# A change to a kernel

A Trainium2 kernel in Tile for eight cores. Each change is traced through the code before it is run; then its result is given, and at the end why.

## The inputs

From the reference program:

~~~python
D_MODEL = 1024
BATCH = 1
SEQ = 1024
DEPTH = 1
GRID_W = 64
CTX_LEN = 256
CHUNK = 128
Q_BLOCK = 128
EPS = 1e-6
ROPE_THETA = 10000.0
N_MOD = 6
A_HEADS = 4
A_HEAD_DIM = 64
A_WIDTH = A_HEADS * A_HEAD_DIM
ATT_Q_HEADS = 8
ATT_KV_HEADS = 2
ATT_HEAD_DIM = 64
ATT_REP = ATT_Q_HEADS // ATT_KV_HEADS
ATT_WIDTH = ATT_Q_HEADS * ATT_HEAD_DIM
ATT_KV_WIDTH = ATT_KV_HEADS * ATT_HEAD_DIM
ATT_SCALE = ATT_HEAD_DIM ** -0.5
ROPE_AXIS_DIM = ATT_HEAD_DIM // 2
ROPE_AXIS_FREQS = ROPE_AXIS_DIM // 2
C_WIDTH = 256
D_MIX = A_WIDTH + ATT_WIDTH + C_WIDTH
D_FF = 2816
OFF_AU = 0
OFF_AV = OFF_AU + A_WIDTH
OFF_Q = OFF_AV + A_WIDTH
OFF_K = OFF_Q + ATT_WIDTH
OFF_V = OFF_K + ATT_KV_WIDTH
OFF_CB = OFF_V + ATT_KV_WIDTH
OFF_CC = OFF_CB + C_WIDTH
OFF_CH = OFF_CC + C_WIDTH
D_IN = OFF_CH + C_WIDTH
kernel_name = "hybrid_parallel_heads_diffusion_trunk"
_first_inputs = setup_float32
~~~

The reference program's inputs, by name, type and shape, before any split over the cores:

~~~text
x: bfloat16 [1, 1024, 1024]
c: bfloat16 [1, 1024]
ctx: bfloat16 [1, 256, 1024]
c_ctx: bfloat16 [1024]
w_mod: bfloat16 [1, 1024, 6144]
b_mod: bfloat16 [1, 6144]
norm1_g: bfloat16 [1, 1024]
w_in: bfloat16 [1, 1024, 2048]
q_norm_g: bfloat16 [1, 64]
k_norm_g: bfloat16 [1, 64]
gmlp_w: bfloat16 [1, 4, 128, 128]
gmlp_b: bfloat16 [1, 4, 128]
conv_c_w: bfloat16 [1, 3, 256]
w_out: bfloat16 [1, 1024, 1024]
norm2_g: bfloat16 [1, 1024]
ffn_up: bfloat16 [1, 1024, 5632]
ffn_conv_w: bfloat16 [1, 3, 5632]
ffn_down: bfloat16 [1, 2816, 1024]
final_g: bfloat16 [1024]
~~~

## The kernel

This version passes the check below. Parts that the changes do not touch are left out, as marked.

~~~python
import numpy as np
import ml_dtypes
from contextlib import ExitStack
from concourse import mybir, bass
from concourse.libnrt import PhysicalAddress, get_dma_mask_from_physical, logical_to_physical_core_id
BF = mybir.dt.bfloat16
F32 = mybir.dt.float32
ALU = mybir.AluOpType
AF = mybir.ActivationFunctionType
AX = mybir.AxisListType
PSUM = bass.MemoryType.PSUM
G8 = [list(range(8))]
EPS = 1e-6
DEPTH = 3
def input_shard_spec():
    return {}
def _tables():
    t = np.arange(1024)
    row, col = (t // 64).astype(np.float64), (t % 64).astype(np.float64)
    inv = 10000.0 ** (-2.0 * np.arange(16) / 32.0)
    ang = np.stack([row[:, None] * inv, col[:, None] * inv], axis=1)
    c, s = np.cos(ang), np.sin(ang)
    cf = np.stack([c, c], axis=2).reshape(1024, 64)
    sf = np.stack([-s, s], axis=2).reshape(1024, 64)
    return np.concatenate([cf, sf], axis=1).astype(np.float32)
def _masks():
    m = np.zeros((8, 18), np.float32)
    for r in range(8):
        if r > 0:
            m[r, r - 1] = 1.0
            m[r, 16] = 1.0
        if r < 7:
            m[r, 8 + r + 1] = 1.0
            m[r, 17] = 1.0
    return m
def kernel(tc, ins, outs):
# ... lines 37 to 39 left out
    rope_d = nc.inline_tensor(_tables(), name="rope_tab")
# ... lines 41 to 57 left out
    SYNC = mybir.DependencyInfo(mybir.DependencyClass.Sync, mybir.DependencyReason.DATA)
    def after(a, b):
        tc.add_manual_dep(a.ins, b.ins.name, SYNC, reason="order")
    es = ExitStack()
    with es:
        es.enter_context(tc.manual_schedule())
        wp = es.enter_context(tc.sbuf_pool(name="wp", bufs=1))
        cp = es.enter_context(tc.sbuf_pool(name="cp", bufs=1))
        er_cm = tc.sbuf_pool(name="er", bufs=1)
        er = er_cm.__enter__()
        ps1 = tc.tile_pool(name="ps1", bufs=1, space=PSUM)
        p1 = ps1.__enter__()
        win = wp.tile([128, 8, 2048], BF, name="win", offset=0)
        wm1 = wp.tile([128, 8, 256], BF, name="wm1", offset=32768)
        wm2 = wp.tile([128, 8, 512], BF, name="wm2", offset=36864)
        wout = wp.tile([128, 8, 1024], BF, name="wout", offset=45056)
        cx = [wp.tile([128, 1024], BF, name=f"cx{t}", offset=135168 + 2048 * t) for t in range(2)]
        cv = er.tile([128, 2, 8], BF, name="cv")
        xt = cp.tile([128, 1024], BF, name="xt")
        ident = cp.tile([128, 128], BF, name="ident")
        stream = []
        def wload(dst, src, hold=None):
            d = sp.dma_start(dst, src)
            if len(stream) >= DEPTH:
                after(d, stream[-DEPTH])
            if hold is not None:
                after(d, hold)
            stream.append(d)
# ... lines 86 to 89 left out
        r1 = er.tile([10, 128], BF, name="r1")
# ... lines 91 to 97 left out
        qg = cp.tile([128, 2, 64], BF, name="qg")
        pool.dma_start(qg[:, 0, :], ins["q_norm_g"][0:1, :].partition_broadcast(128))
        pool.dma_start(qg[:, 1, :], ins["k_norm_g"][0:1, :].partition_broadcast(128))
        rope = er.tile([128, 128], F32, name="rope")
        pool.dma_start(rope[:], rope_d[bass.ds(pid * 128, 128), :])
        mk = cp.tile([128, 18], F32, name="mk")
        pool.dma_start(mk[:], mask_d[bass.ds(pid, 1), :].partition_broadcast(128))
        r2 = er.tile([18, 128], BF, name="r2")
# ... lines 106 to 108 left out
        ones = cp.tile([128, 128], BF, name="ones")
        dve.memset(ones[:], 1.0)
        wz = cp.tile([128, 512], BF, name="wz")
        dve.memset(wz[:], 0.0)
        epsb = cp.tile([128, 1], F32, name="epsb")
        dve.memset(epsb[:], EPS)
        wps = p1.tile([128, 512], F32, name="wps")
        def warm(n, rhs=None):
            for _ in range(n):
                pe.matmul(wps[:], lhsT=ones[:], rhs=wz[:] if rhs is None else rhs, start=True, stop=True)
        def rsq(dst, src):
            act.activation(dst, src, AF.Ln, bias=epsb[0:src.shape[0], :])
            return act.activation(dst, dst, AF.Exp, scale=-0.5)
        th = er.tile([128, 2, 8], F32, name="th")
        dve.tensor_scalar(th[:], cv[:], -1.0, 80.0, ALU.mult, ALU.min)
        ssq = cp.tile([128, 4], F32, name="ssq")
        rs = cp.tile([128, 4], F32, name="rs")
        junk = cp.tile([128, 1024], BF, name="junk")
        sc = cp.tile([128, 2, 8], BF, name="sc")
# ... lines 128 to 136 left out
        r1t = cp.tile([128, 10], F32, name="r1t")
        g1n, bm1 = r1t[:, 0:8], r1t[:, 8:10]
        xn = wp.tile([128, 1024], BF, name="xn", offset=129536)
        cxn = [wp.tile([128, 1024], BF, name=f"cxn{t}", offset=139264 + 2048 * t) for t in range(2)]
        hT = er.tile([128, 8, 130], BF, name="hT")
        hcT = wp.tile([128, 8, 256], BF, name="hcT", offset=147456)
        xT = cp.tile([128, 8, 128], BF, name="xT")
        xnT = er.tile([128, 8, 128], BF, name="xnT")
        cxT = wp.tile([128, 8, 256], BF, name="cxT", offset=143360)
        def trans8(src, dsts, engs):
            for half in range(2):
                tp = p1.tile([128, 4, 128], BF, name="tp", tag="tp", bufs=4)
                for k in range(4):
                    kk = half * 4 + k
                    pe.transpose(tp[:, k, :], src[:, kk * 128:(kk + 1) * 128], ident[:])
                (act.copy if engs[half] else dve.tensor_copy)(dsts(half), tp[:])
        dve.tensor_scalar(cxn[0][:], cx[0][:], rs[:, 2:3], None, ALU.mult)
        r1p = p1.tile([128, 10], BF, name="r1p", tag="tp", bufs=4)
        pe.transpose(r1p[:], r1[:], ident[0:10, 0:10])
        dve.tensor_copy(r1t[:], r1p[:])
        gm = p1.tile([128, 2, 2], F32, name="gm", tag="pj", bufs=3)
# ... lines 158 to 160 left out
        m1 = cp.tile([128, 2, 2], F32, name="m1")
        M1 = cp.tile([128, 8, 2, 2], F32, name="M1")
        m1i = dve.tensor_tensor(m1[:], gm[:], bm1.unsqueeze(2).to_broadcast([128, 2, 2]), ALU.add)
        with tc.collective(replica_groups=G8, shared_outs=[M1[:]], sems=1) as cc:
            inc = cc.remote_dma_broadcast_einops(M1[:], m1[:], remote_sem=cc.sems[0], repeat="R p t v -> S p R t v")
            cc.wait_inc(cc.sems[0], inc, acquire=[M1[:]])
        dve.tensor_scalar(xn[:], xt[:], rs[:, 0:1], None, ALU.mult)
        warm(2)
        win_q = win[:, :, 512:1024]
        wload(cx[1][:], ctx_d[128:256, :], hold=m1i)
        for k in range(2):
            wload(win[:, k * 4:k * 4 + 4, 512:1024], win_v[:, k * 4:k * 4 + 4, 512:1024])
        wload(win[:, :, 256:512], win_v[:, :, 256:512])
        r3 = er.tile([44, 3, 128], BF, name="r3")
        pool.dma_start(r3[:], f_cw.rearrange("w (t p) -> t w p", p=128))
        trans8(xn, lambda h: xnT[:, h * 4:h * 4 + 4, :], (0, 0))
        cxp = []
        for half in range(2):
            tp = p1.tile([128, 4, 128], BF, name="tp", tag="tp", bufs=4)
            for k in range(4):
                kk = half * 4 + k
                pe.transpose(tp[:, k, :], cxn[0][:, kk * 128:(kk + 1) * 128], ident[:])
            cxp.append(tp)
        warm(1)
        M1v = M1[:].rearrange("p r t v -> p (r t) v")
        A1 = cp.tile([128, 8, 2], F32, name="A1")
        dve.scalar_tensor_tensor(A1[:], M1v[:, 8:16, :], 1.0, g1n.unsqueeze(2).to_broadcast([128, 8, 2]), ALU.add, ALU.mult)
        def modul(dst, src, k, v, on_act):
            if on_act:
                act.activation(dst, src, AF.Identity, scale=A1[:, k, v:v + 1], bias=M1v[:, k, v:v + 1])
            else:
                dve.tensor_scalar(dst, src, A1[:, k, v:v + 1], M1v[:, k, v:v + 1], ALU.mult, ALU.add)
        for k in range(8):
            modul(hT[:, k, 1:129], xnT[:, k, :], k, 0, k % 3 == 1)
        for half in range(2):
            act.copy(cxT[:, half * 4:half * 4 + 4, 0:128], cxp[half][:])
        rc = er.tile([128, 2, 2, 64], F32, name="rc")
        for i in (1, 0):
            s_ = 0.125 if i == 0 else 1.0
            dve.scalar_tensor_tensor(rc[:, i, 0, :], rope[:, 0:64], s_, qg[:, i, :], ALU.mult, ALU.mult)
            gsw = qg[:, i, :].rearrange("p (a h f) -> p a h f", a=2, h=2)
            osw = rc[:, i, 1, :].rearrange("p (a h f) -> p a h f", a=2, h=2)
            rsw = rope[:, 64:128].rearrange("p (a h f) -> p a h f", a=2, h=2)
            for hh in range(2):
                dve.scalar_tensor_tensor(osw[:, :, hh, :], rsw[:, :, hh, :], s_, gsw[:, :, 1 - hh, :], ALU.mult, ALU.mult)
        act.activation(junk[:], cx[1][:], AF.Square, scale=1.0 / 32, accum_out=ssq[:, 3:4])
        kv = p1.tile([128, 256], F32, name="kv", tag="pj", bufs=3)
        for k in range(8):
            pe.matmul(kv[:], lhsT=hT[:, k, 1:129], rhs=win[:, k, 1024:1280], start=(k == 0), stop=(k == 7))
        kvs = cp.tile([128, 272], BF, name="kvs")
        KV = cp.tile([128, 8, 272], BF, name="KV")
        for e in range(2):
            pool.tensor_copy(kvs[:, 256 + 8 * e:264 + 8 * e], hT[:, :, 1 + 127 * e])
        def rope_pre(e, dst, src, b_, nh, i):
            av_ = dst.rearrange("p (h d) -> p h d", d=64)
            s3 = src.rearrange("p (h d) -> p h d", d=64)
            e.tensor_tensor(av_, s3, rc[:, i, 0, :].unsqueeze(1).to_broadcast([128, nh, 64]), ALU.mult)
            s5 = src.rearrange("p (h a t f) -> p h a t f", a=2, t=2, f=16)
            b5 = b_.rearrange("p (h a t f) -> p h a t f", a=2, t=2, f=16)
            r4 = rc[:, i, 1, :].rearrange("p (a t f) -> p a t f", a=2, t=2)
            for t in range(2):
                e.tensor_tensor(b5[:, :, :, t, :], s5[:, :, :, 1 - t, :],
                                r4[:, :, t, :].unsqueeze(1).to_broadcast([128, nh, 2, 16]), ALU.mult)
            return e.tensor_tensor(dst, dst, b_, ALU.add)
        s1 = er.tile([128, 16], F32, name="s1")
        kvf = er.tile([128, 256], F32, name="kvf")
        act.copy(kvf[:], kv[:])
        for g in range(2):
            act.activation(junk[:, g * 64:g * 64 + 64], kvf[:, g * 64:g * 64 + 64], AF.Square, scale=0.125, accum_out=s1[:, 12 + g:13 + g])
        pool.tensor_copy(kvs[:, 128:256], kvf[:, 128:256])
        xtp = []
        for half in range(2):
            tp = p1.tile([128, 4, 128], BF, name="tp", tag="tp", bufs=4)
            for k in range(4):
                kk = half * 4 + k
                pe.transpose(tp[:, k, :], xt[:, kk * 128:(kk + 1) * 128], ident[:])
            xtp.append(tp)
        kn = er.tile([128, 128], F32, name="kn")
        kr = er.tile([128, 128], BF, name="kr")
        rb = er.tile([128, 512], F32, name="rb")
        rope_pre(dve, kn[:], kvf[:, 0:128], rb[:, 0:128], 2, 1)
        rsq(s1[:, 12:14], s1[:, 12:14])
        rsq(rs[:, 3:4], ssq[:, 3:4])
        dve.tensor_tensor(kr[:].rearrange("p (h d) -> p h d", d=64), kn[:].rearrange("p (h d) -> p h d", d=64),
                          s1[:, 12:14].unsqueeze(2).to_broadcast([128, 2, 64]), ALU.mult)
        warm(4)
        rp = p1.tile([128, 150], BF, name="rp", tag="tp", bufs=4)
# ... lines 248 to 251 left out
        tk = p1.tile([128, 128], BF, name="tk", tag="tp", bufs=4)
        pe.transpose(tk[:], kr[:], ident[:])
        kvi = dve.tensor_copy(kvs[:, 0:128], tk[:])
        dve.tensor_scalar(cxn[1][:], cx[1][:], rs[:, 3:4], None, ALU.mult)
        with tc.collective(replica_groups=G8, shared_outs=[KV[:]], sems=1) as cc:
            inc = cc.remote_dma_broadcast_einops(KV[:], kvs[:], remote_sem=cc.sems[0], repeat="R p f -> S p R f")
            cc.wait_inc(cc.sems[0], inc, acquire=[KV[:]])
        gbr = cp.tile([4, 128], BF, name="gbr")
        pool.dma_start(gbr[:], ins["gmlp_b"][0])
        selt = cp.tile([4, 2, 128], BF, name="selt")
        pool.dma_start(selt[:], sel_d[:, :, :])
        for c in (0, 1536, 1792, 1280):
            wload(win[:, :, c:c + 256], win_v[:, :, c:c + 256], hold=kvi if c == 0 else None)
        wm2_v = w_mod[:, bass.ds(pid * 512 + 2048, 512)].rearrange("(p j) n -> p j n", p=128)
        for h in range(2):
# ... lines 267 to 273 left out
        def load_up(i, hold=None):
            t = wp.tile([128, 8, 2, 256], BF, name=f"wup{i}", offset=45056 + 16384 + i * 8192)
            for a in range(2):
                wload(t[:, :, a, :], up_v[:, :, a, i * 256:(i + 1) * 256], hold=hold if a == 0 else None)
            wup.append(t)
        def load_dn(i):
            t = wp.tile([128, 2, 1024], BF, name=f"wdn{i}", offset=i * 4096)
            wload(t[:], dn_v[:, 2 * i:2 * i + 2, :])
            wdn.append(t)
        def halo(dst, src, tmp, red):
            for s in range(2):
                dve.tensor_tensor(tmp[:, s, :, :], src(s), mk[:, s * 8:(s + 1) * 8].unsqueeze(1).to_broadcast([128, 8, 8]), ALU.mult)
            dve.tensor_reduce(red, tmp, AX.X, ALU.add)
            dve.tensor_copy(dst[:, :, 0], red[:, 0, :])
            dve.tensor_copy(dst[:, :, 129], red[:, 1, :])
        ht_ = cp.tile([128, 2, 8, 8], F32, name="ht_")
        hr_ = cp.tile([128, 2, 8], F32, name="hr_")
        qf = er.tile([128, 512], F32, name="qf")
        qn = wp.tile([128, 512], F32, name="qn", offset=133120)
        qr = er.tile([128, 512], BF, name="qr")
        sq = er.tile([128, 512], F32, name="sq")
        qp = p1.tile([128, 512], F32, name="qp", tag="pj", bufs=3)
        def q_proj(ks):
            for k in ks:
                pe.matmul(qp[:].rearrange("p (j g d) -> p j g d", g=2, d=64), lhsT=hT[:, k, 1:129],
                          rhs=win_q[:, k, :].rearrange("p (g j d) -> p j g d", g=2, d=64), start=(k == 0), stop=(k == 7))
        for half in range(2):
            act.copy(xT[:, half * 4:half * 4 + 4, :], xtp[half][:])
        r2t = cp.tile([128, 18], F32, name="r2t")
        act.copy(r2t[:], r2p)
        bm2, g2n = r2t[:, 0:4], r2t[:, 4:12]
        ccw = r2t[:, 12:18].rearrange("p (w t) -> p w t", w=3)
        fcwf = cp.tile([128, 3, 44], F32, name="fcwf")
        act.copy(fcwf[:], r3p)
        q_proj(range(4))
        trans8(cxn[1], lambda h: cxT[:, h * 4:h * 4 + 4, 128:256], (0, 1))
        q_proj(range(4, 8))
        modul(hcT[:, 5, :], cxT[:, 5, :], 5, 1, True)
        for k in (0, 1, 2, 3, 4, 6, 7):
            modul(hcT[:, k, :], cxT[:, k, :], k, 1, False)
        for h in range(2):
            act.copy(qf[:, h * 256:h * 256 + 256], qp[:, h * 256:h * 256 + 256])
        act.activation(sq[:], qf[:], AF.Square, scale=0.125)
        rope_pre(pool, qn[:, 0:256], qf[:, 0:256], rb[:, 0:256], 4, 0)
        rope_pre(pool, qn[:, 256:512], qf[:, 256:512], rb[:, 256:512], 4, 0)
        gw = er.tile([128, 4, 128], BF, name="gw")
        pool.dma_start(gw[:], ins["gmlp_w"][0].rearrange("h p q -> p h q"))
        kvc = [p1.tile([128, 256], F32, name=f"kvc{t}", tag="pj", bufs=3) for t in range(2)]
        for k in range(8):
            for t in range(2):
                pe.matmul(kvc[t][:], lhsT=hcT[:, k, t * 128:(t + 1) * 128], rhs=win[:, k, 1024:1280], start=(k == 0), stop=(k == 7))
        QT = [cp.tile([128, 2, 128], BF, name=f"QT{i}") for i in range(2)]
        def q_norm(e, h):
            e.tensor_tensor(qr[:, h * 256:h * 256 + 256].rearrange("p (h d) -> p h d", d=64),
                            qn[:, h * 256:h * 256 + 256].rearrange("p (h d) -> p h d", d=64),
                            s1[:, h * 4:h * 4 + 4].unsqueeze(2).to_broadcast([128, 4, 64]), ALU.mult)
        def q_trans(tq, h):
            for j in range(2):
                pe.transpose(tq[:, j, :], qr[:, h * 256 + j * 128:h * 256 + j * 128 + 128], ident[:])
        KcT = cp.tile([128, 256], BF, name="KcT")
        Vc = cp.tile([128, 2, 128], BF, name="Vc")
        kcb = er.tile([128, 2, 2, 64], BF, name="kcb")
        kg = er.tile([128, 4, 64], F32, name="kg")
        mixT = cp.tile([128, 8, 128], BF, name="mixT")
        wsT = cp.tile([128, 4, 128], BF, name="wsT")
        def projT(dsts, c0, n):
            for t, d in enumerate(dsts):
                if d is None:
                    continue
                for k in range(8):
                    pe.matmul(d, lhsT=win[:, k, c0 + t * 128:c0 + (t + 1) * 128],
                              rhs=hT[:, k, 0:130] if n == 130 else hT[:, k, 1:129], start=(k == 0), stop=(k == 7))
        gg = er.tile([128, 512], F32, name="gg")
        sqc = er.tile([128, 4, 64], F32, name="sqc")
        dve.tensor_reduce(s1[:, 0:8], sq[:].rearrange("p (h d) -> p h d", d=64), AX.X, ALU.add)
        for t in range(2):
            act.activation(sqc[:, 2 * t:2 * t + 2, :], kvc[t][:, 0:128].rearrange("p (h d) -> p h d", d=64), AF.Square, scale=0.125)
        for t in range(2):
            act.copy(Vc[:, t, :], kvc[t][:, 128:256])
        rsq(s1[:, 0:8], s1[:, 0:8])
        dve.tensor_reduce(s1[:, 8:12], sqc[:], AX.X, ALU.add)
        for t in range(2):
            dve.tensor_tensor(kg[:, 2 * t:2 * t + 2, :], kvc[t][:, 0:128].rearrange("p (h d) -> p h d", d=64),
                              qg[:, 1, :].unsqueeze(1).to_broadcast([128, 2, 64]), ALU.mult)
        halo(hT[:], lambda s: KV[:, :, 264 - 8 * s:272 - 8 * s].rearrange("p r k -> p k r"), ht_[:], hr_[:])
        rsq(s1[:, 8:12], s1[:, 8:12])
        act.preload_act_table_set("gelu_apprx_tanh_and_others")
        avu = p1.tile([128, 512], F32, name="avu", tag="pj", bufs=3)
        for k in range(8):
            pe.matmul(avu[:, 0:256], lhsT=hT[:, k, 1:129], rhs=win[:, k, 256:512], start=(k == 0), stop=(k == 7))
        projT([avu[:, 256:384]], 0, 128)
        q_norm(dve, 0)
        q_norm(pool, 1)
        tk2 = p1.tile([128, 2, 128], BF, name="tk2", tag="tp", bufs=4)
        tq0 = p1.tile([128, 2, 128], BF, name="tq", tag="tp", bufs=4)
        q_trans(tq0, 0)
        dve.tensor_tensor(kcb[:].rearrange("p t g d -> p (t g) d"), kg[:], s1[:, 8:12].unsqueeze(2).to_broadcast([128, 4, 64]), ALU.mult)
        dve.tensor_copy(QT[0][:], tq0[:])
        projT([None, avu[:, 384:512]], 0, 128)
        for t in range(2):
            pe.transpose(tk2[:, t, :], kcb[:, t, :, :], ident[:])
        dve.tensor_copy(KcT[:], tk2[:].rearrange("p t n -> p (t n)"))
        act.activation(gg[:], avu[:], AF.Gelu_apprx_tanh)
        act.preload_act_table_set("natural_log_exp_and_others")
        cbs = cp.tile([128, 2, 128], F32, name="cbs")
        m2 = cp.tile([128, 4], F32, name="m2")
        M2 = cp.tile([128, 8, 4], F32, name="M2")
        M2v = M2[:].rearrange("p r t -> p (r t)")
        G1 = M2v[:, 0:8]
        B2 = M2v[:, 8:16]
        A2 = cp.tile([128, 8], F32, name="A2")
        g2r = xt[:].rearrange("p (f n) -> p f n", f=8)
        ps1.__exit__(None, None, None)
        for i in range(5):
            load_up(i)
            load_dn(i)
        ps2 = tc.tile_pool(name="ps2", bufs=1, space=PSUM, reuse_waits="tile")
        p2 = ps2.__enter__()
        SS = [p2.tile([128, 1536], F32, name=f"S{i}", offset=6144 * i) for i in range(2)]
        TT = [p2.tile([128, 512], F32, name=f"T{i}", offset=12288 + 2048 * i) for i in range(2)]
        Sb = [SS[i][:, 0:1280] for i in range(2)]
        pt0 = TT[0][:, 0:256].bitcast(BF).rearrange("p (t n) -> p t n", n=128)
        pt1 = TT[1][:, 0:384].bitcast(BF).rearrange("p (t n) -> p t n", n=128)
        Oa = TT[0][:, 256:512].rearrange("p (j g d) -> p j g d", g=2, d=64)
        Op = [Oa[:, j % 2, :, :] for j in range(4)]
        Pb = [wp.tile([128, 1280], BF, name=f"P{i}", offset=126976 + i * 2560) for i in range(2)]
        PTb = [wp.tile([128, 10, 128], BF, name=f"PT{i}", offset=135168 + i * 2560) for i in range(2)]
        sums = cp.tile([128, 8], F32, name="sums")
        nmx = cp.tile([128, 8], F32, name="nmx")
        rin = cp.tile([128, 8], F32, name="rin")
        Ob = cp.tile([128, 8, 64], BF, name="Ob")
        def scores(n):
            j, g = n // 2, n % 2
            pr = slice(g * 64, g * 64 + 64)
            S = Sb[n % 2]
            q_ = QT[j // 2][pr, j % 2, :]
            for r in range(2):
                pe.matmul(S[:, r * 512:(r + 1) * 512], lhsT=q_, rhs=KV[pr, r * 4:(r + 1) * 4, 0:128], start=True, stop=True)
            pe.matmul(S[:, 1024:1280], lhsT=q_, rhs=KcT[pr, :], start=True, stop=True)
        def rowmax(n):
            dve.tensor_reduce(nmx[:, n:n + 1], Sb[n % 2], AX.X, ALU.max, negate=True)
        def expo(n):
            act.activation(Pb[n % 2][:], Sb[n % 2], AF.Exp, bias=nmx[:, n:n + 1], accum_out=sums[:, n:n + 1])
        def transp(n):
            for t in range(10):
                pe.transpose(pt0[:, t, :] if t < 4 else pt1[:, t - 4, :], Pb[n % 2][:, t * 128:(t + 1) * 128], ident[:])
        def evac_a(n):
            act.copy(PTb[n % 2][:, 0:4, :], pt0)
        def evac_d(n):
            dve.tensor_copy(PTb[n % 2][:, 4:10, :], pt1)
        def pv(n):
            g = n % 2
            for t in range(10):
                rhs = KV[:, t, 128 + g * 64:192 + g * 64] if t < 8 else Vc[:, t - 8, g * 64:g * 64 + 64]
                pe.matmul(Op[n // 2][:, g, :], lhsT=PTb[n % 2][:, t, :], rhs=rhs, start=(t == 0), stop=(t == 9))
        Obv = Ob[:].rearrange("p (g j) d -> p j g d", g=2)
        def normo(j):
            dve.tensor_tensor(Obv[:, j:j + 2, :, :], Oa, rin[:, 2 * j:2 * j + 4].rearrange("p (j g) -> p j g", g=2).unsqueeze(3).to_broadcast([128, 2, 2, 64]), ALU.mult)
        mo = [None] * 8
        def mo_part(f, ks, first, last):
            for i, k in enumerate(ks):
                pe.matmul(mo[f][:, 0:128], lhsT=wout[:, k, f * 128:(f + 1) * 128], rhs=mixT[:, k, :],
                          start=(first and i == 0), stop=(last and i == len(ks) - 1))
        def o_trans(dst, hs):
            for i, t in enumerate(hs):
                pe.transpose(dst[:, i, :], Ob[:, 2 * t:2 * t + 2, :], ident[:])
        ug = gg[:, 256:512].rearrange("p (t n) -> p t n", t=2)
        vg = gg[:, 0:256].rearrange("p (h d) -> p h d", d=64)
        mu = cp.tile([128, 4], F32, name="mu")
        var = cp.tile([128, 4], F32, name="var")
        vsq = cp.tile([128, 4, 64], F32, name="vsq")
        vln = cp.tile([128, 4, 64], BF, name="vln")
        zz = cp.tile([128, 2, 130], F32, name="zz")
        ccs = cp.tile([128, 2, 130], F32, name="ccs")
        yy = cp.tile([128, 2, 128], F32, name="yy")
        y2 = vsq[:].rearrange("p h d -> p (h d)").rearrange("p (t n) -> p t n", t=2)
        def short_conv():
            for w in range(3):
                dst = yy[:] if w == 0 else y2
                pool.tensor_tensor(dst, zz[:, :, w:w + 128], ccw[:, w, :].unsqueeze(2).to_broadcast([128, 2, 128]), ALU.mult)
                if w:
                    pool.tensor_tensor(yy[:], yy[:], y2, ALU.add)
            pool.tensor_tensor(mixT[:, 6:8, :], cbs[:], yy[:], ALU.mult)
        scores(0)
        rowmax(0)
        scores(1)
        rowmax(1)
        expo(0)
        expo(1)
        slot = TT[1][:, 384:512]
        pcc = TT[0][:, 0:260].rearrange("p (t n) -> p t n", t=2)
        pch = TT[1][:, 0:260].rearrange("p (t n) -> p t n", t=2)
        tq1 = TT[0][:, 260:388].bitcast(BF).rearrange("p (t n) -> p t n", t=2)
        q_trans(tq1, 1)
        projT([pcc[:, t, :] for t in range(2)], 1536, 130)
        dve.tensor_copy(QT[1][:], tq1)
        dve.tensor_copy(ccs[:], pcc)
        projT([pch[:, t, :] for t in range(2)], 1792, 130)
        for _ in range(8):
            pe.matmul(TT[0][:, 388:512], lhsT=ones[:], rhs=wz[:, 0:124], start=True, stop=True)
        scores(2)
        dve.tensor_tensor(zz[:], pch, ccs[:], ALU.mult)
        rowmax(2)
        dve.tensor_reduce(mu[:], vg, AX.X, ALU.add)
        dve.tensor_scalar(mu[:], mu[:], 1.0 / 64, None, ALU.mult)
        pool.tensor_tensor(vg, vg, mu[:].unsqueeze(2).to_broadcast([128, 4, 64]), ALU.subtract)
        pool.tensor_tensor(vsq[:], vg, vg, ALU.mult)
        for n in range(8):
            if 0 < n < 6:
                scores(n + 2)
            if n > 0:
                pv(n - 1)
            transp(n)
            if n in (1, 2):
                projT([slot] if n == 1 else [None, slot], 1280, 128)
            elif n == 3:
                gm2 = TT[1][:, 384:388]
                for t in range(4):
                    for j in range(8):
                        pe.matmul(gm2[:, t:t + 1], lhsT=wm2[:, j, t * 128:(t + 1) * 128], rhs=sc[:, 0, j:j + 1], start=(j == 0), stop=(j == 7))
            elif n < 7:
                for _ in range((3, 0, 0, 0, 3, 4, 8)[n]):
                    pe.matmul(slot, lhsT=ones[:], rhs=wz[:, 0:128], start=True, stop=True)
            if 0 < n < 7:
                expo(n + 1)
            if 0 < n < 6:
                rowmax(n + 2)
            if n == 4:
                dve.reciprocal(rin[:, 0:4], sums[:, 0:4])
            evac_a(n)
            evac_d(n)
            if n == 7:
                dve.reciprocal(rin[:, 4:8], sums[:, 4:8])
            if n in (1, 2):
                dve.tensor_copy(cbs[:, n - 1, :], slot)
            if n == 3:
                dve.tensor_tensor(m2[:], gm2, bm2, ALU.add)
                with tc.collective(replica_groups=G8, shared_outs=[M2[:]], sems=1) as cc:
                    inc = cc.remote_dma_broadcast_einops(M2[:], m2[:], remote_sem=cc.sems[0], repeat="R p t -> S p R t")
                    cc.wait_inc(cc.sems[0], inc, acquire=[M2[:]])
            if n == 2:
                dve.tensor_reduce(var[:], vsq[:], AX.X, ALU.add)
                dve.tensor_scalar(var[:], var[:], 1.0 / 64, None, ALU.mult)
            if n == 3:
                rsq(var[:], var[:])
                pool.tensor_tensor(vln[:], vg, var[:].unsqueeze(2).to_broadcast([128, 4, 64]), ALU.mult)
                short_conv()
            if n == 4:
                normo(0)
            if n == 6:
                pool.tensor_copy(g2r, M2v[:, 24:32].unsqueeze(2).to_broadcast([128, 8, 128]))
                b2 = p2.tile([128, 512], F32, name="b2", offset=4096)
                to = b2[:, 0:128].bitcast(BF).rearrange("p (t n) -> p t n", t=2)
                mx = b2[:, 256:512].rearrange("p (t n) -> p t n", t=2)
                mo[1] = p2.tile([128, 512], F32, name="mo1", offset=2048)
                tw = mo[1][:, 256:512].bitcast(BF).rearrange("p (h n) -> p h n", h=4)
                o_trans(to, (0, 2))
                for h in range(4):
                    pe.transpose(tw[:, h, :], gw[:, h, :], ident[:])
                dve.tensor_copy(mixT[:, 2:5:2, :], to)
                act.copy(wsT[:], tw)
        for f in (0, 1, 3, 4, 5):
            if f != 1:
                mo[f] = p2.tile([128, 512], F32, name=f"mo{f}", offset=2048 * f)
            mo_part(f, (6, 7, 2, 4), True, False)
            if f == 0:
                for t in range(2):
                    for h in (2 * t, 2 * t + 1):
                        pe.matmul(mx[(h % 2) * 64:(h % 2) * 64 + 64, t, :], lhsT=vln[:, h, :], rhs=wsT[:, h, :], start=True, stop=False)
                    pe.matmul(mx[:, t, :], lhsT=selt[:, t, :], rhs=gbr[:], start=False, stop=True)
            if f == 1:
                pv(7)
        dve.tensor_tensor(mixT[:, 0:2, :], mx, ug, ALU.mult)
        normo(2)
        mo[2] = p2.tile([128, 512], F32, name="mo2", offset=4096)
        to2 = TT[1][:, 0:128].bitcast(BF).rearrange("p (t n) -> p t n", t=2)
        o_trans(to2, (1, 3))
        for f in (0, 1, 3, 4, 5):
            mo_part(f, (0, 1), False, False)
        mo_part(2, (6, 7, 2, 4, 0, 1), True, False)
        mo[6], mo[7] = mo[0], mo[1]
        dve.tensor_copy(mixT[:, 3:6:2, :], to2)
        dve.scalar_tensor_tensor(A2[:], M2v[:, 16:24], 1.0, g2n, ALU.add, ALU.mult)
        er_cm.__exit__(None, None, None)
        wk = es.enter_context(tc.sbuf_pool(name="wk", bufs=2, reuse_waits="tile"))
        lt = es.enter_context(tc.sbuf_pool(name="lt", bufs=1, reuse_waits="tile"))
        x1T = lt.tile([128, 8, 128], F32, name="x1T")
        x1b = KV[:].rearrange("p r f -> p (r f)")[:, 0:1024].rearrange("p (f n) -> p f n", f=8)
        sq2 = junk[:].rearrange("p (f n) -> p f n", f=8)
        u2 = lt.tile([128, 8, 128], F32, name="u2")
        msq = TT[0][:, 0:128]
        for f in range(8):
            mo_part(f, (3, 5) if f < 6 else (2, 3, 4, 5, 6, 7, 0, 1), f >= 6, True)
            dve.scalar_tensor_tensor(x1T[:, f, :], mo[f][:, 0:128], G1[:, f:f + 1], xT[:, f, :], ALU.mult, ALU.add)
            act.activation(sq2[:, f, :], x1T[:, f, :], AF.Square, scale=1.0 / 32)
            pool.tensor_copy(x1b[:, f, :], x1T[:, f, :])
        for f in range(8):
            pe.matmul(msq, lhsT=ones[:], rhs=sq2[:, f, :], start=(f == 0), stop=(f == 7))
        rr = ccs[:, 0, 0:128]
        rri = rsq(rr, msq)
        g2p = []
        for h in range(2):
            g2p.append(p2.tile([128, 512], F32, name=f"g2p{h}", offset=2048 * (4 + h)))
            for t in range(4):
                pe.matmul(g2p[h][:, t * 128:(t + 1) * 128], lhsT=g2r[:, h * 4 + t, :], rhs=ident[:], start=True, stop=True)
        tx = TT[1][:].bitcast(BF).rearrange("p (f n) -> p f n", n=128)
        for f in range(8):
            pe.transpose(tx[:, f, :], x1b[:, f, :], ident[:])
        x1 = lt.tile([128, 1024], BF, name="x1")
        g2b = lt.tile([128, 1024], F32, name="g2b")
        h2T = lt.tile([128, 8, 130], BF, name="h2T")
        hb = lt.tile([128, 2, 8], BF, name="hb")
        hf = lt.tile([128, 2, 8], F32, name="hf")
        HB = lt.tile([128, 8, 2, 8], BF, name="HB")
        for e in range(2):
            c = 127 * e
            dve.scalar_tensor_tensor(hf[:, e, :], x1T[:, :, c], rr[:, c:c + 1], A2[:], ALU.mult, ALU.mult)
        hbi = dve.tensor_tensor(hb[:], hf[:], B2.unsqueeze(1).to_broadcast([128, 2, 8]), ALU.add)
        with tc.collective(replica_groups=G8, shared_outs=[HB[:]], sems=1) as cc:
            inc = cc.remote_dma_broadcast_einops(HB[:], hb[:], remote_sem=cc.sems[0], repeat="R p e k -> S p R e k")
            cc.wait_inc(cc.sems[0], inc, acquire=[HB[:]])
        for k in range(8):
            dve.scalar_tensor_tensor(u2[:, k, :], x1T[:, k, :], A2[:, k:k + 1], rr, ALU.mult, ALU.mult)
            if k % 4 == 3:
                dve.tensor_scalar(h2T[:, k, 1:129], u2[:, k, :], B2[:, k:k + 1], None, ALU.add)
            else:
                act.activation(h2T[:, k, 1:129], u2[:, k, :], AF.Identity, bias=B2[:, k:k + 1])
        fg = lt.tile([128, 1024], BF, name="fg")
# ... lines 602 to 607 left out
        ps4 = tc.tile_pool(name="ps4", bufs=1, space=PSUM, reuse_waits="tile")
        p4 = ps4.__enter__()
        us = [p4.tile([128, 130], F32, name=f"u{i}", offset=2048 * i) for i in range(6)]
        dn = [p4.tile([128, 512], F32, name=f"dn{i}", offset=12288 + 2048 * i) for i in range(2)]
        gts = [None] * 22
        YOn = [wp.tile([128, 1024], BF, name=f"YOn{r}", offset=45056 + 2048 * r) for r in range(1, 4)]
        YOb = [wp.tile([128, 4, 512], BF, name=f"YOb{i}", offset=45056 + 8192 + 4096 * i) for i in range(2)]
# ... lines 615 to 617 left out
        def down(i):
            for n in range(2):
                pe.matmul(dn[n][:], lhsT=gts[i][:], rhs=wdn[i // 2][:, i % 2, n * 512:(n + 1) * 512], start=(i == 0), stop=(i == 21))
        def up(i, a, cols):
            wt = wup[i // 2]
            c0 = (i % 2) * 128
            for k in range(8):
                pe.matmul(us[(2 * i + a) % 6][:, cols], lhsT=wt[:, k, a, c0:c0 + 128], rhs=h2T[:, k, cols], start=(k == 0), stop=(k == 7))
        def conv(i, a):
            u_ = us[(2 * i + a) % 6]
            ti = a * 22 + i
            t1 = wk.tile([128, 128], F32, name="t1", tag=f"t1{a}", bufs=2)
            act.activation(t1[:], u_[:, 1:129], AF.Copy, scale=fcwf[:, 1, ti:ti + 1])
            t2 = wk.tile([128, 128], F32, name="t2", tag=f"t2{a}", bufs=2)
            dve.scalar_tensor_tensor(t2[:], u_[:, 0:128], fcwf[:, 0, ti:ti + 1], t1[:], ALU.mult, ALU.add)
            t3 = wk.tile([128, 128], F32, name="t3", tag=f"t3{a}", bufs=2)
            dve.scalar_tensor_tensor(t3[:], u_[:, 2:130], fcwf[:, 2, ti:ti + 1], t2[:], ALU.mult, ALU.add)
            return t3
        def fin(i, cvd):
            sg = wk.tile([128, 128], F32, name="sg", tag="sg", bufs=2)
            act.activation(sg[:], cvd[1][:], AF.Silu)
            gt = wk.tile([128, 128], BF, name="gt", tag="gt", bufs=5)
            (dve if i == 21 else pool).tensor_tensor(gt[:], sg[:], cvd[0][:], ALU.mult)
            gts[i] = gt
# ... lines 642 to 676 left out
        x2 = wp.tile([128, 1024], F32, name="x2", offset=61440)
        xg = wp.tile([128, 1024], F32, name="xg", offset=61440 + 4096)
        fs = cp.tile([128, 4], F32, name="fs")
        fr = lt.tile([128, 1], F32, name="fr")
        yo = wp.tile([128, 1024], BF, name="yo", offset=61440 + 8192)
# ... lines 682 to 701 left out
                def phys(r):
                    return logical_to_physical_core_id(arm.logical - rank + r, arm.node_id_4, trn_type="TRN2")
# ... lines 704 to 723 left out
~~~

## The check

Each version is built for the chip and then run in the instruction-level simulator with its race detector on. The run must end, and the outputs must be finite and agree with the reference within bounds. A version can fail by a data race, a semaphore race, a deadlock, NaN or inf, wrong values, a read of memory that it has not written, or a refusal by the build. The simulator fills memory that was never written with NaN and refuses most reads of bytes that still belong to an earlier tile. Tile gives a tile its slot at its first write; tiles of one tag take their slots in the order in which the code first writes them, while other ready work may be reordered; a deadlock over slots is found when the kernel is built.

## Change 1, to the kernel above

~~~diff
--- before.py
+++ after.py
@@ -192,10 +192,9 @@
                 dve.tensor_scalar(dst, src, A1[:, k, v:v + 1], M1v[:, k, v:v + 1], ALU.mult, ALU.add)
         for k in range(8):
             modul(hT[:, k, 1:129], xnT[:, k, :], k, 0, k % 3 == 1)
-        for half in range(2):
-            act.copy(cxT[:, half * 4:half * 4 + 4, 0:128], cxp[half][:])
+        act.copy(cxT[:, 0:4, 0:128], cxp[0][:])
         rc = er.tile([128, 2, 2, 64], F32, name="rc")
-        for i in (1, 0):
+        def rope_tab(i):
             s_ = 0.125 if i == 0 else 1.0
             dve.scalar_tensor_tensor(rc[:, i, 0, :], rope[:, 0:64], s_, qg[:, i, :], ALU.mult, ALU.mult)
             gsw = qg[:, i, :].rearrange("p (a h f) -> p a h f", a=2, h=2)
@@ -203,7 +202,8 @@
             rsw = rope[:, 64:128].rearrange("p (a h f) -> p a h f", a=2, h=2)
             for hh in range(2):
                 dve.scalar_tensor_tensor(osw[:, :, hh, :], rsw[:, :, hh, :], s_, gsw[:, :, 1 - hh, :], ALU.mult, ALU.mult)
-        act.activation(junk[:], cx[1][:], AF.Square, scale=1.0 / 32, accum_out=ssq[:, 3:4])
+        rope_tab(1)
+        dve.tensor_copy(cxT[:, 4:8, 0:128], cxp[1][:])
         kv = p1.tile([128, 256], F32, name="kv", tag="pj", bufs=3)
         for k in range(8):
             pe.matmul(kv[:], lhsT=hT[:, k, 1:129], rhs=win[:, k, 1024:1280], start=(k == 0), stop=(k == 7))
@@ -240,6 +240,7 @@
         rb = er.tile([128, 512], F32, name="rb")
         rope_pre(dve, kn[:], kvf[:, 0:128], rb[:, 0:128], 2, 1)
         rsq(s1[:, 12:14], s1[:, 12:14])
+        act.activation(junk[:], cx[1][:], AF.Square, scale=1.0 / 32, accum_out=ssq[:, 3:4])
         rsq(rs[:, 3:4], ssq[:, 3:4])
         dve.tensor_tensor(kr[:].rearrange("p (h d) -> p h d", d=64), kn[:].rearrange("p (h d) -> p h d", d=64),
                           s1[:, 12:14].unsqueeze(2).to_broadcast([128, 2, 64]), ALU.mult)
@@ -252,6 +253,8 @@
         tk = p1.tile([128, 128], BF, name="tk", tag="tp", bufs=4)
         pe.transpose(tk[:], kr[:], ident[:])
         kvi = dve.tensor_copy(kvs[:, 0:128], tk[:])
+        rope_tab(0)
+        dve.tensor_copy(xT[:, 4:8, :], xtp[1][:])
         dve.tensor_scalar(cxn[1][:], cx[1][:], rs[:, 3:4], None, ALU.mult)
         with tc.collective(replica_groups=G8, shared_outs=[KV[:]], sems=1) as cc:
             inc = cc.remote_dma_broadcast_einops(KV[:], kvs[:], remote_sem=cc.sems[0], repeat="R p f -> S p R f")
@@ -297,8 +300,7 @@
             for k in ks:
                 pe.matmul(qp[:].rearrange("p (j g d) -> p j g d", g=2, d=64), lhsT=hT[:, k, 1:129],
                           rhs=win_q[:, k, :].rearrange("p (g j d) -> p j g d", g=2, d=64), start=(k == 0), stop=(k == 7))
-        for half in range(2):
-            act.copy(xT[:, half * 4:half * 4 + 4, :], xtp[half][:])
+        act.copy(xT[:, 0:4, :], xtp[0][:])
         r2t = cp.tile([128, 18], F32, name="r2t")
         act.copy(r2t[:], r2p)
         bm2, g2n = r2t[:, 0:4], r2t[:, 4:12]
@@ -375,7 +377,6 @@
         dve.tensor_copy(KcT[:], tk2[:].rearrange("p t n -> p (t n)"))
         act.activation(gg[:], avu[:], AF.Gelu_apprx_tanh)
         act.preload_act_table_set("natural_log_exp_and_others")
-        cbs = cp.tile([128, 2, 128], F32, name="cbs")
         m2 = cp.tile([128, 4], F32, name="m2")
         M2 = cp.tile([128, 8, 4], F32, name="M2")
         M2v = M2[:].rearrange("p r t -> p (r t)")
@@ -395,7 +396,8 @@
         pt0 = TT[0][:, 0:256].bitcast(BF).rearrange("p (t n) -> p t n", n=128)
         pt1 = TT[1][:, 0:384].bitcast(BF).rearrange("p (t n) -> p t n", n=128)
         Oa = TT[0][:, 256:512].rearrange("p (j g d) -> p j g d", g=2, d=64)
-        Op = [Oa[:, j % 2, :, :] for j in range(4)]
+        Ob2 = TT[1][:, 384:512].rearrange("p (g d) -> p g d", d=64)
+        Op = [Oa[:, 0, :, :], Oa[:, 1, :, :], Ob2, Oa[:, 0, :, :]]
         Pb = [wp.tile([128, 1280], BF, name=f"P{i}", offset=126976 + i * 2560) for i in range(2)]
         PTb = [wp.tile([128, 10, 128], BF, name=f"PT{i}", offset=135168 + i * 2560) for i in range(2)]
         sums = cp.tile([128, 8], F32, name="sums")
@@ -427,8 +429,8 @@
                 rhs = KV[:, t, 128 + g * 64:192 + g * 64] if t < 8 else Vc[:, t - 8, g * 64:g * 64 + 64]
                 pe.matmul(Op[n // 2][:, g, :], lhsT=PTb[n % 2][:, t, :], rhs=rhs, start=(t == 0), stop=(t == 9))
         Obv = Ob[:].rearrange("p (g j) d -> p j g d", g=2)
-        def normo(j):
-            dve.tensor_tensor(Obv[:, j:j + 2, :, :], Oa, rin[:, 2 * j:2 * j + 4].rearrange("p (j g) -> p j g", g=2).unsqueeze(3).to_broadcast([128, 2, 2, 64]), ALU.mult)
+        def normo(j, src, c):
+            dve.tensor_tensor(Obv[:, j:j + c, :, :], src, rin[:, 2 * j:2 * j + 2 * c].rearrange("p (j g) -> p j g", g=2).unsqueeze(3).to_broadcast([128, c, 2, 64]), ALU.mult)
         mo = [None] * 8
         def mo_part(f, ks, first, last):
             for i, k in enumerate(ks):
@@ -446,14 +448,13 @@
         zz = cp.tile([128, 2, 130], F32, name="zz")
         ccs = cp.tile([128, 2, 130], F32, name="ccs")
         yy = cp.tile([128, 2, 128], F32, name="yy")
-        y2 = vsq[:].rearrange("p h d -> p (h d)").rearrange("p (t n) -> p t n", t=2)
+        y2 = rb[:, 0:256].rearrange("p (t n) -> p t n", t=2)
         def short_conv():
             for w in range(3):
                 dst = yy[:] if w == 0 else y2
                 pool.tensor_tensor(dst, zz[:, :, w:w + 128], ccw[:, w, :].unsqueeze(2).to_broadcast([128, 2, 128]), ALU.mult)
                 if w:
                     pool.tensor_tensor(yy[:], yy[:], y2, ALU.add)
-            pool.tensor_tensor(mixT[:, 6:8, :], cbs[:], yy[:], ALU.mult)
         scores(0)
         rowmax(0)
         scores(1)
@@ -463,88 +464,88 @@
         slot = TT[1][:, 384:512]
         pcc = TT[0][:, 0:260].rearrange("p (t n) -> p t n", t=2)
         pch = TT[1][:, 0:260].rearrange("p (t n) -> p t n", t=2)
-        tq1 = TT[0][:, 260:388].bitcast(BF).rearrange("p (t n) -> p t n", t=2)
-        q_trans(tq1, 1)
+        tq1 = slot.bitcast(BF).rearrange("p (t n) -> p t n", t=2)
+        gm2 = slot[:, 0:4]
         projT([pcc[:, t, :] for t in range(2)], 1536, 130)
-        dve.tensor_copy(QT[1][:], tq1)
         dve.tensor_copy(ccs[:], pcc)
         projT([pch[:, t, :] for t in range(2)], 1792, 130)
-        for _ in range(8):
-            pe.matmul(TT[0][:, 388:512], lhsT=ones[:], rhs=wz[:, 0:124], start=True, stop=True)
+        dve.tensor_reduce(mu[:], vg, AX.X, ALU.add)
+        dve.tensor_scalar(mu[:], mu[:], 1.0 / 64, None, ALU.mult)
+        for _ in range(7):
+            pe.matmul(TT[0][:, 260:512], lhsT=ones[:], rhs=wz[:, 0:252], start=True, stop=True)
         scores(2)
         dve.tensor_tensor(zz[:], pch, ccs[:], ALU.mult)
-        rowmax(2)
-        dve.tensor_reduce(mu[:], vg, AX.X, ALU.add)
-        dve.tensor_scalar(mu[:], mu[:], 1.0 / 64, None, ALU.mult)
         pool.tensor_tensor(vg, vg, mu[:].unsqueeze(2).to_broadcast([128, 4, 64]), ALU.subtract)
         pool.tensor_tensor(vsq[:], vg, vg, ALU.mult)
+        rowmax(2)
+        short_conv()
         for n in range(8):
             if 0 < n < 6:
                 scores(n + 2)
             if n > 0:
                 pv(n - 1)
             transp(n)
-            if n in (1, 2):
-                projT([slot] if n == 1 else [None, slot], 1280, 128)
-            elif n == 3:
-                gm2 = TT[1][:, 384:388]
-                for t in range(4):
+            if n == 0:
+                q_trans(tq1, 1)
+            elif n in (2, 3):
+                for t in (2 * n - 4, 2 * n - 3):
                     for j in range(8):
                         pe.matmul(gm2[:, t:t + 1], lhsT=wm2[:, j, t * 128:(t + 1) * 128], rhs=sc[:, 0, j:j + 1], start=(j == 0), stop=(j == 7))
-            elif n < 7:
-                for _ in range((3, 0, 0, 0, 3, 4, 8)[n]):
+            elif n in (1, 4):
+                for _ in range(2):
                     pe.matmul(slot, lhsT=ones[:], rhs=wz[:, 0:128], start=True, stop=True)
             if 0 < n < 7:
                 expo(n + 1)
             if 0 < n < 6:
                 rowmax(n + 2)
-            if n == 4:
-                dve.reciprocal(rin[:, 0:4], sums[:, 0:4])
             evac_a(n)
             evac_d(n)
-            if n == 7:
-                dve.reciprocal(rin[:, 4:8], sums[:, 4:8])
-            if n in (1, 2):
-                dve.tensor_copy(cbs[:, n - 1, :], slot)
+            if n == 0:
+                dve.tensor_copy(QT[1][:], tq1)
+            if n in (2, 3):
+                dve.tensor_tensor(m2[:, 2 * n - 4:2 * n - 2], gm2[:, 2 * n - 4:2 * n - 2], bm2[:, 2 * n - 4:2 * n - 2], ALU.add)
             if n == 3:
-                dve.tensor_tensor(m2[:], gm2, bm2, ALU.add)
                 with tc.collective(replica_groups=G8, shared_outs=[M2[:]], sems=1) as cc:
                     inc = cc.remote_dma_broadcast_einops(M2[:], m2[:], remote_sem=cc.sems[0], repeat="R p t -> S p R t")
                     cc.wait_inc(cc.sems[0], inc, acquire=[M2[:]])
-            if n == 2:
+            if n == 5:
+                dve.reciprocal(rin[:, 0:4], sums[:, 0:4])
+                normo(0, Oa, 2)
                 dve.tensor_reduce(var[:], vsq[:], AX.X, ALU.add)
                 dve.tensor_scalar(var[:], var[:], 1.0 / 64, None, ALU.mult)
-            if n == 3:
+            if n == 6:
                 rsq(var[:], var[:])
                 pool.tensor_tensor(vln[:], vg, var[:].unsqueeze(2).to_broadcast([128, 4, 64]), ALU.mult)
-                short_conv()
-            if n == 4:
-                normo(0)
-            if n == 6:
                 pool.tensor_copy(g2r, M2v[:, 24:32].unsqueeze(2).to_broadcast([128, 8, 128]))
                 b2 = p2.tile([128, 512], F32, name="b2", offset=4096)
                 to = b2[:, 0:128].bitcast(BF).rearrange("p (t n) -> p t n", t=2)
                 mx = b2[:, 256:512].rearrange("p (t n) -> p t n", t=2)
                 mo[1] = p2.tile([128, 512], F32, name="mo1", offset=2048)
                 tw = mo[1][:, 256:512].bitcast(BF).rearrange("p (h n) -> p h n", h=4)
+                pcb = mo[1][:, 0:256].rearrange("p (t n) -> p t n", t=2)
                 o_trans(to, (0, 2))
                 for h in range(4):
                     pe.transpose(tw[:, h, :], gw[:, h, :], ident[:])
+                projT([pcb[:, t, :] for t in range(2)], 1280, 128)
                 dve.tensor_copy(mixT[:, 2:5:2, :], to)
                 act.copy(wsT[:], tw)
-        for f in (0, 1, 3, 4, 5):
-            if f != 1:
-                mo[f] = p2.tile([128, 512], F32, name=f"mo{f}", offset=2048 * f)
+                dve.reciprocal(rin[:, 4:6], sums[:, 4:6])
+                normo(2, Ob2.unsqueeze(1), 1)
+                dve.tensor_tensor(mixT[:, 6:8, :], pcb, yy[:], ALU.mult)
+        dve.reciprocal(rin[:, 6:8], sums[:, 6:8])
+        for f in (0, 3, 4, 5):
+            mo[f] = p2.tile([128, 512], F32, name=f"mo{f}", offset=2048 * f)
+        for f in (0, 3, 4, 5, 1):
             mo_part(f, (6, 7, 2, 4), True, False)
             if f == 0:
                 for t in range(2):
                     for h in (2 * t, 2 * t + 1):
                         pe.matmul(mx[(h % 2) * 64:(h % 2) * 64 + 64, t, :], lhsT=vln[:, h, :], rhs=wsT[:, h, :], start=True, stop=False)
                     pe.matmul(mx[:, t, :], lhsT=selt[:, t, :], rhs=gbr[:], start=False, stop=True)
-            if f == 1:
+            if f == 4:
                 pv(7)
         dve.tensor_tensor(mixT[:, 0:2, :], mx, ug, ALU.mult)
-        normo(2)
+        normo(3, Oa[:, 0:1, :, :], 1)
         mo[2] = p2.tile([128, 512], F32, name="mo2", offset=4096)
         to2 = TT[1][:, 0:128].bitcast(BF).rearrange("p (t n) -> p t n", t=2)
         o_trans(to2, (1, 3))
~~~

### Trace

1. Hunks, in order.
 - cxT: half 0 stays on ACT, half 1 goes to DVE. The rc loop becomes `rope_tab(i)`, with only `rope_tab(1)` called here. The Square of `cx[1]` leaves.
 - That Square returns after `rsq(s1[:, 12:14], ...)`, before `rsq(rs[:, 3:4], ...)`.
 - `rope_tab(0)` and the copy of `xtp[1]` to xT follow `kvi` on DVE. ACT keeps only `xtp[0]`.
 - Tile `cbs` goes.
 - `Ob2` is TT[1] 384:512, and `Op` is remapped. `normo` takes source and count.
 - y2 moves from vsq to `rb[:, 0:256]`. short_conv loses its mixT multiply.
 - In the attention prologue and loop, tq1 and gm2 lie in `slot`. The loop also has split m2, new normo places and `pcb` in mo[1].
 - In the output part, f=1 moves last, pv(7) moves to f==4, and `normo(3, ...)` is added.

2. Tag "tp" (4 buffers), first-write order in the printed lines: r1p, xn0, xn1, cxp0, cxp1, xtp0, xtp1, rp, tk, two for cxn[1], tk2, tq0. Slots from r1p=0: cxp0 3, cxp1 0, xtp0 1, xtp1 2, rp 3, tk 0. Can a moved reader stall its own successor? tk needs cxp1 released. The reader `dve.tensor_copy(cxT[:, 4:8, 0:128], cxp[1][:])` precedes kr's product on DVE and needs only older PE work. The cxn[1] tiles need two free slots: tk is read by kvi, and `dve.tensor_copy(xT[:, 4:8, :], xtp[1][:])` comes after kvi and before cxn[1] is even scaled. rp needs cxp0, read by the ACT copy before kv. Every edge points back in program order, so there is no slot cycle.

3. rc: `rope_pre(dve, kn[:], ..., 2, 1)` reads rc[:, 1], written by `rope_tab(1)`. The pool calls for q read rc[:, 0], written by `rope_tab(0)` after kvi and well before `rope_pre(pool, qn[:, 0:256], ...)`. Both halves have a writer before their first read.

4. Square of cx[1]: junk was partly written by the two g squares before. Now the full write follows them on ACT, and nobody reads junk between. `ssq[:, 3:4]` is written before `rsq(rs[:, 3:4], ssq[:, 3:4])`, and rs before the cxn[1] scaling. The tile cx[1] is live until that scaling anyway. Closed.

5. xT: 4:8 by DVE, 0:4 by ACT, so all eight chunks are written before the x1T step. cxT columns 0:128 are likewise complete before the hcT modulation. Reading bf16 from PSUM is legal on VectorE and ScalarE.

6. y2 in rb: rb is an er tile of 512 fp32 columns, so 0:256 splits as 2 × 128. Earlier users are the DVE rope (0:128) and pool rope_pre, all written earlier and tracked by Tile. short_conv ends before `er_cm.__exit__`. With y2 gone from vsq, does var still see squares? vsq is written once by pool before the loop and reduced at n=5, with no writer between. Correct.

7. Before the loop: pcc is TT[0] 0:260, and fillers write 260:512 with rhs width 252, which matches. Oa begins at 256, but its first pv is at n=1. zz reads pch from TT[1] before transp(0) rewrites those bytes, which is a tracked WAR. mu precedes the pool subtract. yy is formed from zz and ccw, both present.

8. The slot by trips (TT[1] 384:512; pt1 uses 0:384).
 - n=0: q_trans fills both 128-column bf16 tiles, DVE copies to QT[1]. First use of QT[1] is scores(4), at n=2.
 - n=1: filler.
 - n=2: gm2 columns 0,1, added into m2[:, 0:2]. n=3: columns 2,3 into m2[:, 2:4], then the collective reads the full m2.
 - n=4: filler. n=5: pv(4) into Ob2[:, 0]. n=6: pv(5) into Ob2[:, 1], then normo(2).
 - n=7: no slot write.
 Do starts break open sums in bank 7? The Trainium skill's PSUM page says `first_mm` clears bits over the bank, not data, and that matmuls complete in program order. Each group (8 or 10 matmuls) is issued whole before the next start or transpose in that bank. No partial sum is lost. DVE reads and PE writes of this bank are within one tensor, so Tile serialises them.

9. Oa by trips: pv(0),(1) write Oa[:, 0]; pv(2),(3) write Oa[:, 1], ending at n=4. `normo(0, Oa, 2)` runs at n=5 with sums 0:4 complete. pv(6) rewrites Oa[:, 0] only at n=7, after that read. pv(7) is at f==4, then `normo(3, Oa[:, 0:1, :, :], 1)` with rin 6:8 from sums 6:8, complete since expo(7) at n=6. normo(2) uses rin 4:6, where sums[5] comes from expo(5) at n=4. Shapes: out [128,1,2,64], source the same after `unsqueeze(1)`, scalar broadcast the same. o_trans (0,2) takes Ob 0:2 and 4:6, which are j=0,1 of both g, written by normo(0); (1,3) takes j=2,3. Values agree.

10. pcb: mo[1] at 2048 and b2 at 4096 lie on SS[0] (0..6144). Its last reader is expo(6), issued at n=5, so the space is released by n=6. pcb is 0:256 and tw 256:512, disjoint. `dve.tensor_tensor(mixT[:, 6:8, :], pcb, yy[:], ALU.mult)` has one PSUM input and a bf16 SBUF output; it replaces cbs × yy with the same columns 1280:1536. mo_part(1) writes 0:128 of mo[1] after reading mixT 6 and 7, hence after pcb is read, and its start comes after tw and pcb groups closed. mo[3] at 6144 waits for expo(7).

11. Is win still there at n=6? wdn0..4 have offsets 0..20480 over win's bytes 0..32768, and their loads are written before ps2. The unchanged lines already read win afterwards (1536, 1792), so the slot mechanism must hold the wdn write until win's release, which depends on all its accessors. The last accessor moves from n=2 to n=6, so the SP queue stays held after load_up(0) until then. Does the PE's path to n=6 need something behind it? PE needs KV, Vc, QT, PTb, wm2, hT, Ob and gw, none loaded behind load_dn(0). M2, sent at n=3, is first used by pool at `g2r` and by DVE after the loop. vln and g2r on pool are not needed by the n=6 projection. So no cycle appears, wherever the remote DMA is queued. The engine executing wait_inc is not printed, and no printed line makes PE, ACT or DVE need M2 before that projection.

12. Output part: bank 0 mo[0], bank 1 mo[1], bank 2 mx then mo[2], banks 3-5 mo[3..5], bank 6 pv(7). mx is read into mixT 0:2 before mo[2] is first written. Reordering f=1 to the end leaves each bank one start followed by its continuations. to2 in TT[1] 0:128 comes after pt1's last evacuation and does not touch Ob2's bytes.

13. No missing writer, lost bit, illegal operand or backward wait was found. The riskiest access is `projT([pcb[:, t, :] for t in range(2)], 1280, 128)`, a late read of win whose bytes wdn claims. It closes because `load_dn` makes the claim through a new tile whose first write waits for all of win's accessors, as the unchanged projections at 1536 and 1792 already require. The expectation is a pass, with small residual doubt over where the collective's wait sits.

Verdict before the run: it passes the check (chance of passing: 85 in 100).

### Result

The version passed the check.

## Why change 1 passed

A near version produced NaN or inf:

~~~text
concourse.bass_interp.WorkerFailure: Worker process crashed during simulation: 1 (exit code 1), 2 (exit code 1), 3 (exit code 1), 4 (exit code 1), 5 (exit code 1), 6 (exit code 1), 7 (exit code 1), 8 (exit code 1)
Worker 1 raised bass_rust.NonfiniteError: dt.float32@var_518_set:[[4, 128], [1, 4]]_acted has 263 nan elements, 51.3671875%
(The other workers' errors are in this exception's `raised`, and on stderr.)
~~~

From that version to this one:

~~~diff
--- before.py
+++ after.py
@@ -449,5 +449,5 @@
         ccs = cp.tile([128, 2, 130], F32, name="ccs")
         yy = cp.tile([128, 2, 128], F32, name="yy")
-        y2 = vsq[:].rearrange("p h d -> p (h d)").rearrange("p (t n) -> p t n", t=2)
+        y2 = rb[:, 0:256].rearrange("p (t n) -> p t n", t=2)
         def short_conv():
             for w in range(3):
~~~

The weak place is the scratch buffer of `short_conv`. The change moves that call ahead of the loop, after `pool.tensor_tensor(vsq[:], vg, vg, ALU.mult)` and `rowmax(2)`, and moves `dve.tensor_reduce(var[:], vsq[:], AX.X, ALU.add)` to n == 5. vsq must therefore hold its squares across the whole conv. `y2 = rb[:, 0:256]...` keeps it so: rb's earlier readers, the `rope_pre` adds, are written before, and Tile orders the reuse.

The near version differs only in that line: y2 is a view of all 256 columns of vsq. The taps w = 1 and w = 2 overwrite the squares, so the reduce at n == 5 averages the signed products `zz * ccw` of the last tap. Where the mean falls below -EPS, `rsq(var[:], var[:])` takes Ln of a negative number. The message names a `var` tile of [128, 4] written on ACT with 263 of 512 values NaN, about half, as sums of mixed sign would give.

In the kernel before the change the same alias was harmless: the reduce stood at n == 2 and `short_conv()` at n == 3. Tile keeps the written order of conflicting accesses to the same bytes, so an overwritten value is simply lost, with no race to report.

On a chip. No chip run of this version is shown, and a pass in the simulator leaves that open.

The trace in hindsight. Step 6 decided it: "vsq is written once by pool before the loop and reduced at n=5, with no writer between."

Step 2, false: "tk2, tq0" as first-write order. `q_trans(tq0, 0)` comes before the transposes into tk2, so tq0 is first written before tk2. The count also rests on left-out lines.

Step 12, false: "leaves each bank one start". Bank 2 takes four mx starts and then mo[2]'s, and banks 0 and 1 start again for mo[6] and mo[7]; earlier groups there on the same partitions are already complete or read.

Step 11's open doubt is settled: by default `cc.wait_inc` holds no engine, and later users of M2 wait. The run also shows that the longer hold on win does not deadlock.

To carry over. When a change moves a helper ahead of the reduction of some tile, check whether the helper's scratch is a view of that tile, since Tile will order the overwrite faithfully and report no race.
